# A change to a kernel

A Trainium2 kernel in raw Bass. Each change is traced through the code before it is run; then its result is given, and at the end why.

## The inputs

From the reference program:

~~~python
D_MODEL = 1024
BATCH = 1
SEQ = 256
DEPTH = 2
GDN_HEADS = D_MODEL // 256
GDN_DK = 128
GDN_DV = 128
GDN_CONV = 4
GDN_CHUNK = 64
MOBA_HEADS = D_MODEL // 128
MOBA_DH = 64
MOBA_BLOCK = 256
MOBA_TOPK = 3
MOBA_QCHUNK = 32
ROPE_DIMS = MOBA_DH // 4
ROPE_THETA = 500000.0
GDN_QK_W = GDN_HEADS * GDN_DK
GDN_V_W = GDN_HEADS * GDN_DV
MOBA_W = MOBA_HEADS * MOBA_DH
D_MIX = GDN_V_W + MOBA_W
IN_SPLITS = (GDN_QK_W, GDN_QK_W, GDN_V_W, GDN_HEADS, GDN_HEADS, GDN_V_W, MOBA_W, MOBA_W, MOBA_W)
N_IN = sum(IN_SPLITS)
D_FF = 256 * ((8 * D_MODEL // 3 + 255) // 256)
FFN_CONV = 3
DEEPNORM_ALPHA = (2 * DEPTH) ** 0.25
DEEPNORM_BETA = (8 * DEPTH) ** -0.25
LN_EPS = 1e-5
NORM_EPS = 1e-6
DEPTH_2 = 1
HEAD_DIM = 64
N_DIFF_HEADS = D_MODEL // 2 // (2 * HEAD_DIM)
DIFF_WIDTH = N_DIFF_HEADS * 2 * HEAD_DIM
N_DIL_HEADS = D_MODEL // 2 // HEAD_DIM
DIL_WIDTH = N_DIL_HEADS * HEAD_DIM
MIX_WIDTH = DIFF_WIDTH + DIL_WIDTH
DIL_PATTERNS = ((128, 1), (512, 4), (2048, 16))
def setup_inputs(seed=0):
    out = dict(first_inputs(seed))
    for name, value in second_inputs(seed + 1).items():
        if name != "x":
            out[name + "_2"] = value
    return out
def setup_inputs(seed=0):
    import zlib
    import numpy as np
    out = dict(_drawn_inputs(seed))
    spreads = {}
    factors = {'gdn_norm_g': 5.669,
     'ffn_conv_b': 5.227,
     'norm1_g_2': 2.776,
     'lam_q2_2': 5.885,
     'lam_k2_2': 4.862,
     'subln_g_2': 4.244,
     'norm2_g_2': 3.745,
     'norm_f_g_2': 2.871}
    for name, (base, spread) in spreads.items():
        noise = np.random.default_rng([zlib.crc32(name.encode()), seed]).standard_normal(out[name].shape)
        drawn = base * np.exp(spread * noise) if base else spread * noise
        out[name] = __import__('jax').numpy.asarray(drawn.astype(out[name].dtype))
    for name, factor in factors.items():
        out[name] = (out[name] * factor).astype(out[name].dtype)
    return out
~~~

## The kernel

This version passes the check below. Parts that the changes do not touch are left out, as marked.

~~~python
import numpy as np
from contextlib import ExitStack
import concourse.bass as bass
from concourse import mybir
F32 = mybir.dt.float32
U32 = mybir.dt.uint32
ACT = mybir.ActivationFunctionType
ALU = mybir.AluOpType
AX = mybir.AxisListType
P = 128
S = 256
T = S // P
D = 1024
KT = D // P
DEPTH = 2
H = 4
DK = 128
CHUNK = 64
FF = 2816
# ... lines 20 to 22 left out
NE, CAP = 16, 32
BUCKETS, BIAS_HEADS = 32, 12
# ... lines 25 to 29 left out
SBUF_FLOATS = 53200
# ... lines 31 to 43 left out
GU_RING = 4
HALF = FF // 2
HT = HALF // P
# ... lines 47 to 49 left out
UP_BANKS = (0, 1, 4, 5)
SECOND_BANKS = (0, 1, 4, 5, 4, 5, 4, 5, 4, 5, 4, 5)
# ... lines 52 to 58 stand in the diff
def constants():
    i = np.arange(P)[:, None]
    j = np.arange(P)[None, :]
    same = (i // CHUNK) == (j // CHUNK)
    neg = lambda ok: np.where(ok, 0.0, NEG)
    token, b = i % CHUNK, np.arange(CHUNK)[None, :]
    parts = {
# ... lines 66 to 83 left out
    for h in range(P // DH):
        for c in range(ROPE_HALF):
            a, b = h * DH + c, h * DH + ROPE_HALF + c
            cos[[a, b]] = np.cos(ang[:, c])
            sin[a], sin[b] = -np.sin(ang[:, c]), np.sin(ang[:, c])
    parts["cos"], parts["sin"] = cos, sin
    jj = np.arange(3 * P)[None, :]
# ... lines 91 to 98 stand in the diff
        cols += a.shape[1]
    return np.ascontiguousarray(np.concatenate([np.asarray(a, np.float32) for a in parts.values()], 1)), at
def bias_tables():
    rel = np.arange(-(S - 1), S + 1)
    n = np.abs(rel)
    half, exact = BUCKETS // 2, BUCKETS // 4
    nf = np.maximum(n, 1).astype(np.float32)
# ... lines 106 to 108 left out
    table = np.zeros((BUCKETS + 1, 2 * S), np.float32)
    table[bucket, np.arange(2 * S)] = 1.0
    table[BUCKETS] = np.where(count > 0, np.log(np.maximum(count, 1)), NEG)
# ... lines 112 to 127 left out
def build(nc, a, out, scratch, CAT):
    ctx = ExitStack()
    with ctx:
        free = SBUF_FLOATS
        arena = ctx.enter_context(nc.sbuf_tensor("arena", [P, free], F32))
        ps = [ctx.enter_context(nc.psum_tensor(f"bank{i}", [P, 512], F32)) for i in range(8)]
        sems = {}
        def sem(name):
            if name not in sems:
                sems[name] = ctx.enter_context(nc.semaphore(name))
            return sems[name]
        def at(l, name, k):
            return l * PER[name] + k
        class Region:
            def __init__(self, lo, hi):
                self.at, self.hi = lo, hi
            def take(self, *dims):
                n = int(np.prod(dims))
                assert self.at + n <= self.hi, (dims, self.at, n, self.hi)
                v = arena[:, self.at:self.at + n]
                self.at += n
                if len(dims) == 2:
                    v = v.rearrange("p (x y) -> p x y", y=dims[1])
                if len(dims) == 3:
                    v = v.rearrange("p (x y z) -> p x y z", y=dims[1], z=dims[2])
                if len(dims) == 4:
                    v = v.rearrange("p (x y z w) -> p x y z w", y=dims[1], z=dims[2], w=dims[3])
                return v
# ... lines 156 to 158 left out
        table = lambda name: const[:, CAT[name][0]:CAT[name][0] + CAT[name][1]]
        ident, ones = table("ident"), table("ones")
        ln_eps, norm_eps, subln_eps = (table("eps")[:, i:i + 1] for i in range(3))
        x = keep.take(T, D)
        xT = keep.take(KT, S)
        mixT = keep.take(KT, S)
# ... lines 165 to 172 left out
        gate_up_ring = Region(ring_at, free).take(GU_RING, 2, FF)
        down_region = Region(ring_at + GU_RING * 2 * FF, free)
        down_ring = [down_region.take(r, D) for _, r in DOWN_CHUNKS]
        after_experts_ring = down_region.at
        def slot(u, n=None):
# ... lines 178 to 213 left out
        att_probs_t = Region(kept_end, free).take(2, 4, S)
        out_square = q_squares.rearrange("p x y -> p (x y)").rearrange("p (x y) -> p x y", y=P)
        feed_forward = Region(kept_end, free)
        hidT = feed_forward.take(FT, S)
        ff_conv = feed_forward.take(3, 2, S)
        a_end = layer_scratch.at
# ... lines 220 to 245 stand in the diff
            v = c_tiny[:, second_tiny_at[0]:second_tiny_at[0] + n]
            second_tiny_at[0] += n
# ... lines 248 to 267 stand in the diff
            sp.dma_start(x[:, 0, :], a["x"][0, 0:P, :]).then_inc(sem("x_in0"), 16)
            sp.sem_inc(sem("rows_used"), ROW_UNITS)
# ... lines 270 to 281 left out
            def stream(l, u, halves, before=None):
                name, value = before or (used(l, u - RING) if u >= RING else used(l - 1, UNITS + u - RING))
                sp.wait_ge(sem(name), value)
                for to_, from_ in halves:
                    sp.dma_start(to_, from_).then_inc(sem(f"slot_in{u % RING}"), 16)
# ... lines 287 to 297 left out
            with sp.Fori(0, DEPTH) as l:
                name, value = used(l - 1, UNITS - RING)
                sp.wait_ge(sem(name), value)
# ... lines 301 to 303 left out
                for u, name in enumerate(UNITS_IN):
# ... lines 305 to 307 left out
                    if u == RING - 1:
                        sp.wait_ge(sem("x_rows"), at(l, "x_rows", 2))
                        c = a["gdn_conv_w"][bass.ds(l, 1)].rearrange("o j (t p) -> (o j t) p", p=P)
                        sp.dma_start(conv_rows[0:48, 0, :], c).then_inc(sem("conv_in"), 16)
                        f = a["ffn_conv_w"][bass.ds(l, 1)].rearrange("o j (t p) -> (o j t) p", p=P)
                        sp.dma_start(conv_rows[0:88, 1, :], f[0:88, :]).then_inc(sem("conv_in"), 16)
                        sp.dma_start(conv_rows[0:44, 2, :], f[88:132, :]).then_inc(sem("conv_in"), 8 * 2)
                        sp.dma_start(conv_rows[44:88, 2, :], a["ffn_conv_b"][bass.ds(l, 1)].rearrange("o (t p) -> (o t) p", p=P)).then_inc(sem("conv_in"), 16)
                        for i in range(2):
                            for to_, name_ in ((dt_bias, "gdn_dt_bias"), (a_log, "gdn_a_log")):
                                sp.dma_start(to_[CHUNK * i:CHUNK * i + CHUNK, :], a[name_][bass.ds(l, 1), i, :].broadcast_to([CHUNK, PAIRS])).then_inc(sem("small_in"), 16)
                        sp.dma_start(norm_gain, a["gdn_norm_g"][bass.ds(l, 1), :].rearrange("o p -> p o")).then_inc(sem("small_in"), 16)
                        sp.dma_start(ln_g, bcast(a["ln1_g"], l, D)).then_inc(sem("ln1_in"), 16)
                        sp.dma_start(ln_b, bcast(a["ln1_b"], l, D)).then_inc(sem("ln1_in"), 16)
                for i in range(2):
                    stream(l, U_OUT + i, rows(a["w_out"], l, 4 * i, 4, U_OUT + i))
                for i in range(11):
# ... lines 325 to 329 left out
                    if i == RING - 1:
                        sp.wait_ge(sem("x_rows"), at(l, "x_rows", 4))
                        sp.dma_start(ln_g, bcast(a["ln2_g"], l, D)).then_inc(sem("ln2_in"), 16)
                        sp.dma_start(ln_b, bcast(a["ln2_b"], l, D)).then_inc(sem("ln2_in"), 16)
# ... lines 334 to 338 left out
                stream(DEPTH, u, columns(a["w_in_2"], 0, c, 512, u), ("projected_2", 2 * (u - RING + 1)) if u >= RING else None)
            for i in range(2):
# ... lines 341 to 350 stand in the diff
                lo = j // D_RING * HALF + c0
# ... lines 352 to 374 stand in the diff
            stream_down(1, range(DOWNS))
            with sp.Fori(2, NE) as e:
                stream_gate_up(e, range(KT))
                stream_down(e, range(DOWNS))
            for t in range(T):
                sp.wait_ge(sem("final_rows"), t + 1)
                sp.dma_start(out[0, t * P:(t + 1) * P, :], x[:, t, :]).then_inc(sem("stored"), 16)
            sp.wait_ge(sem("stored"), 16 * T)
        @block.gpsimd
        def _(pool):
# ... lines 385 to 392 left out
            pool.dma_start(scratch.rearrange("h (p n) -> h p n", p=P), distance_bias[0:BIAS_HEADS, :].unsqueeze(1).broadcast_to([BIAS_HEADS, P, 2 * S])).then_inc(sem("bias_out"), 16)
            with pool.Fori(0, DEPTH) as l:
# ... lines 395 to 399 left out
                nc.gpsimd.tensor_tensor(att_q, att_q, q_swapped, ALU.add).then_inc(sem("q_rotated"), 1)
                pool.wait_ge(sem("rows_used"), l * ROW_UNITS + (ROW_UNITS + 1))
                pool.sem_inc(sem("gain_free"), 1)
                pool.dma_start(gain, a["norm1_g_2"].broadcast_to([P, D])).then_inc(sem("gain_in1"), 16)
            pool.wait_ge(sem("bias_out"), 16)
            for h in range(BIAS_HEADS):
                v = scratch[h:h + 1, P - 1:P - 1 + P * (2 * S - 1)].rearrange("o (p n) -> (o p) n", p=P)[:, 0:3 * P]
                pool.dma_start(bias12[:, h, :], v).then_inc(sem("bias_back"), 16)
            pool.dma_start(subln_gain, a["subln_g_2"].broadcast_to([P, P])).then_inc(sem("second_small_in"), 16)
# ... lines 409 to 414 stand in the diff
            pool.dma_start(gain, a["norm_f_g_2"].broadcast_to([P, D])).then_inc(sem("gain_in3"), 16)
        LAYER_PAIRS = [("causal", n) for n in range(4)]
# ... lines 417 to 430 left out
        def out_read(l, pairs, pi):
            kind = pairs[pi][0]
            done = sum(1 for k_, _ in pairs[:pi + 1] if k_ == kind)
            return (sem("diff_read"), done) if kind == "diff" else (sem("attended_read"), at(l, "attended_read", done))
        @block.tensor
        def _(pe):
            mm, tr = nc.tensor.matmul, nc.tensor.transpose
            def unit_in(l, u):
                r = u % RING
                halves = 1 if r == 0 else 0
                own = 0 if l is DEPTH else halves
                pe.wait_ge(sem(f"slot_in{r}"), l * (UNITS // RING * 32 - 16 * halves) + 32 * (u // RING + 1) - 16 * own)
# ... lines 443 to 460 left out
            def tokens(u, t, bank, half=None):
                w = slot(u, 512)
                for k in range(KT) if half is None else range(KT // 2 * half, KT // 2 * (half + 1)):
                    last = mm(ps[bank][:, :], xT[:, k, t * P:(t + 1) * P], w[:, k, :], start=(k == 0), stop=(k == KT - 1))
                return last
            def rows_product(l, lhsT, u0, tiles, ready, between=None, k_first=0):
                split = len(tiles) - 2
                done, K = 0, sum(tiles)
# ... lines 469 to 672 left out
                        pe.wait_ge(sem("squares"), at(l, "squares", 1))
# ... lines 674 to 836 left out
            def second_fill(i):
# ... lines 838 to 843 left out
                if i >= 16:
                    diff_mix_half(2 * (i - 16))
# ... lines 846 to 905 stand in the diff
                        last = tr(ps[HID_BANKS[b]][:, (m % 2) * P:(m % 2 + 1) * P], hidden[:, m, :], ident)
                    last.then_inc(sem("expert_hidden_transposed"), 1)
                for j in range(DOWNS):
                    half, b = j // D_RING, j % D_RING
                    c0, n = DOWN_CHUNKS[b]
                    if half == 0:
                        pe.wait_ge(sem("expert_hidden_copied"), e * 3 + c0 // 512 + 1)
                    pe.wait_ge(sem(f"d_in{b}"), e * 32 + 16 * (half + 1))
                    for r in range(n):
                        for q in range(4):
# ... lines 916 to 927 stand in the diff
        def _(act):
            f = nc.scalar.activation
            def copy_x1T(l, n):
                act.wait_ge(sem("x1_transposed"), at(l, "x1_transposed", 2 * n + 2))
                f(xT[:, 4:8, P:2 * P], ps[7][:, :].rearrange("p (x y) -> p x y", y=P), ACT.Copy).then_inc(sem("x1_copied"), 1)
            def attention(l, pairs, at_step={}):
                n = 2 * len(pairs)
                for i in range(n + 5):
# ... lines 936 to 944 left out
                    if 2 <= i < n + 2:
# ... lines 946 to 953 left out
                        f(PT[:, b // 2 % 2, 0:w:kts, (b % 2) * P:(b % 2 + 1) * P],
                          ps[transposed_bank(kind, b)][:, 0:w * P].rearrange("p (x y) -> p x y", y=P)[:, ::kts, :], ACT.Copy).then_inc(sem("probs_copied"), 1)
# ... lines 956 to 962 left out
            with act.Fori(0, DEPTH) as l:
# ... lines 964 to 971 left out
                def silu(i):
                    act.wait_ge(sem("convolved"), at(l, "convolved", i + 1))
                    v = qkv[:, CONV_CHANNELS[i]:CONV_CHANNELS[i] + 2, :]
                    if i in (2, 3):
                        to_ = v
                    else:
                        by_block = (key_blocks if i < 2 else value_blocks).rearrange("p (c g) i b -> p g i c b", g=PAIRS)
                        to_, v = by_block[:, i % 2], v.rearrange("p i (c b) -> p i c b", b=CHUNK)
# ... lines 980 to 1020 left out
                f(q_squares, qkv[:, 0:4, :], ACT.Square).then_inc(sem("squares"), 1)
# ... lines 1022 to 1068 left out
                def layer_norm_root(n, t):
                    act.wait_ge(sem("norm_stats"), at(l, "norm_stats", 2 * n + t + 1))
                    f(inv_std[:, t, :], mean_var[:, t, 1:2], ACT.Sqrt, bias=ln_eps).then_inc(sem("norm_root"), 1)
# ... lines 1072 to 1075 left out
                for j in range(FT + 1):
                    if j < FT:
# ... lines 1078 to 1080 left out
                        for gv in range(2):
                            c = gv * FT + j
                            last = f(ff_conv[:, j % 3, gv, :], ps[UP_BANKS[j % 4]][:, gv * S:(gv + 1) * S], ACT.Identity,
                                     scale=conv_w[:, 136 + c:137 + c], bias=conv_w[:, 180 + c:181 + c])
# ... lines 1085 to 1093 left out
                f(inv_rms[:, 0:1], sum_sq[:, 0:1], ACT.Sqrt, scale=1.0 / D, bias=norm_eps).then_inc(sem("first_rms_root"), 1)
                layer_norm_root(1, 1)
            L = DEPTH
            def rms(n, t):
                if n == 0:
                    act.wait_ge(sem("x_rows"), at(L, "x_rows", t + 1))
                elif n == 1:
# ... lines 1101 to 1108 stand in the diff
            copy_x1T(L, 0)
            def copy_projected(n):
# ... lines 1111 to 1114 left out
                f(d_, ps[SECOND_BANKS[n]][:, :], ACT.Copy).then_inc(sem("projected_2_read"), 1)
            act.wait_ge(sem("lambda_dots"), 1)
            f(lambda_parts[:, 2:4], lambda_parts[:, 0:2], ACT.Exp).then_inc(sem("lambda_exps"), 1)
            for n in range(4):
                copy_projected(n)
            def diff_roots():
                act.wait_ge(sem("diff_sums"), 1)
                f(lambda_parts, lambda_parts, ACT.Sqrt, scale=1.0 / P, bias=subln_eps).then_inc(sem("diff_root"), 1)
            def diff_mixed(t):
                act.wait_ge(sem("diff_transposed"), t + 1)
# ... lines 1125 to 1145 stand in the diff
                    f(expert_gate[0:64, c0:c0 + n], ps[b][0:64, 0:n], ACT.Silu).then_inc(sem("expert_silu"), 1)
                for b, (c0, n) in enumerate(PIECES):
# ... lines 1148 to 1153 stand in the diff
                last.then_inc(sem("expert_out"), 1)
            for t in range(T):
                rms(2, t)
        @block.vector
        def _(v):
            w = nc.vector
            def attention(l, pairs, at_step={}):
                n = 2 * len(pairs)
                for i in range(n + 5):
                    if i in at_step:
                        at_step[i]()
                    if i < n:
# ... lines 1166 to 1171 left out
                        for m in range(2):
                            if kind == "causal":
                                bias = table("causal")
                            else:
                                bias = bias12[:, pr if kind == "diff" else H + 2 * pr + m, :]
                            w.scalar_tensor_tensor(E[:, i % 4, m, 0:n_], ps[score_banks(kind, i)[m]][:, 0:n_], DH ** -0.5, bias[:, P - P * t:P - P * t + n_], ALU.mult, ALU.add)
                        v.drain()
                        w.tensor_reduce(neg_max[:, i % 4, :], E[:, i % 4, :, 0:n_], AX.X, ALU.max, negate=True).then_inc(sem("scores_biased"), 1)
# ... lines 1180 to 1251 left out
            with v.Fori(0, DEPTH) as l:
# ... lines 1253 to 1409 left out
                def partial(m):
                    v.wait_ge(sem("mix_partial"), at(l, "mix_partial", m + 1))
                    xs = x[:, m // 2, (m % 2) * 512:(m % 2 + 1) * 512]
                    w.scalar_tensor_tensor(xs, xs, ALPHA, ps[m % 2][:, :], ALU.mult, ALU.add).then_inc(sem("partial_added"), 1)
# ... lines 1414 to 1434 left out
            def rms(n, t, dst, done):
# ... lines 1436 to 1438 left out
                w.reciprocal(inv_rms[:, t:t + 1], inv_rms[:, t:t + 1])
                v.drain()
                w.scalar_tensor_tensor(dst[:, t, :], x[:, t, :], inv_rms[:, t:t + 1], gain, ALU.mult, ALU.mult).then_inc(sem(done), 1)
            L = DEPTH
# ... lines 1443 to 1449 stand in the diff
            v.drain()
            for n in range(2):
                last = w.tensor_reduce(lambda_parts[:, n:n + 1], lambda_vectors[:, 2 * n, :], AX.X, ALU.add)
# ... lines 1453 to 1458 left out
            v.wait_ge(sem("bias_back"), 16 * BIAS_HEADS)
            diff_sq = lambda_parts
            def diff_sums():
                squares = qaT.rearrange("p x y -> p (x y)")
# ... lines 1463 to 1466 left out
                w.tensor_reduce(diff_sq, squares.rearrange("p (a n) -> p a n", n=P), AX.X, ALU.add).then_inc(sem("diff_sums"), 1)
            def diff_scaled():
# ... lines 1469 to 1471 left out
                for t in range(T):
                    for h in range(H):
                        o_ = diff_out[:, t, h * P:(h + 1) * P]
                        last = w.scalar_tensor_tensor(o_, o_, diff_sq[:, 4 * t + h:4 * t + h + 1], subln_gain, ALU.mult, ALU.mult)
# ... lines 1476 to 1478 left out
                xs = x[:, m // 2, (m % 2) * 512:(m % 2 + 1) * 512]
                w.tensor_add(xs, xs, ps[4 + m % 2][:, :]).then_inc(sem("partial_added"), 1)
# ... lines 1481 to 1487 stand in the diff
                    v.wait_ge(sem("rows_used"), (DEPTH + 1) * ROW_UNITS + 2)
                for nh in range(2):
# ... lines 1490 to 1540 stand in the diff
                        m = 2 if odd == 0 or b < 2 else 1
                        if b < 2:
                            blocks = lambda y: y.rearrange("p (s n r) -> p r s n", n=P, r=2)[:, odd, :, :]
                        else:
# ... lines 1545 to 1550 stand in the diff
                last.then_inc(sem("expert_out"), 1)
                for t in range(T):
                    v.wait_ge(sem("expert_placed"), e * T + t + 1)
                    for nh in range(2):
# ... lines 1555 to 1563 stand in the diff
_INS = ["x", "w_in", "gdn_conv_w", "gdn_a_log", "gdn_dt_bias", "gdn_norm_g", "w_out", "ln1_g", "ln1_b", "w_up",
        "ffn_conv_w", "ffn_conv_b", "w_down", "ln2_g", "ln2_b", "norm1_g_2", "w_in_2", "lam_q1_2", "lam_k1_2",
        "lam_q2_2", "lam_k2_2", "subln_g_2", "w_out_2", "rel_bias_2", "norm2_g_2", "w_router_2", "w_gate_2",
        "w_up_2", "w_down_2", "norm_f_g_2"]
def kernel(**inputs):
    import concourse.bacc as bacc
    from concourse.bass_utils import run_bass_kernel_spmd
    nc = bacc.Bacc("TRN2", target_bir_lowering=False, num_devices=1)
# ... lines 1572 to 1577 stand in the diff
            v = np.ascontiguousarray(v.reshape(DEPTH, PAIRS, 2).transpose(0, 2, 1))
        arrays[name] = v.reshape(1, -1) if v.ndim == 1 else v
    a = {name: nc.dram_tensor("in_" + name, v.shape, mybir.dt.from_np(v.dtype), kind="ExternalInput").ap() for name, v in arrays.items()}
    out = nc.dram_tensor("out", (1, S, D), F32, kind="ExternalOutput").ap()
    scratch = nc.dram_tensor("bias_rows", (BIAS_HEADS, P * 2 * S), F32, kind="Internal").ap()
# ... lines 1583 to 1585 left out
~~~

## The check

Each version is built for the chip and then run in the instruction-level simulator with its race detector on. The run must end, and the outputs must be finite and agree with the reference within bounds. A version can fail by a data race, a semaphore race, a deadlock, NaN or inf, wrong values, a read of memory that it has not written, or a refusal by the build. The simulator fills memory that was never written with NaN and refuses most reads of bytes that still belong to an earlier tile.

## Change 1, to the kernel above

~~~diff
--- before.py
+++ after.py
@@ -52,7 +52,7 @@
 SECOND_FILL = {**{i: range(3 * i, 3 * i + 3) for i in range(8)}, 8: (24,), 9: (25,), 10: (26, 27), 11: (28, 29), 12: (30, 31)}
 SECOND_READS = {1: 4, 2: 5, 3: 6, 5: 7, 6: 8, 7: 9, 10: 10, 12: 11}
 AHEAD = 3
-XE_BANKS, FIRST = (3, 4, 6, 7), 4 * CAP
+EXTRA = GU_RING
 ROWS_BANKS = (2, 3, 6, 7)
 H2_BANKS = (0, 1, 4, 5)
 HID_BANKS, OUT_BANKS = (3, 4, 6), (6, 7, 3, 4)
@@ -91,8 +91,7 @@
     parts["causal"] = neg(jj <= i + P)
     parts["tok_row"] = np.broadcast_to(np.arange(S)[None, :], (P, S))
     parts["tok_col"] = np.concatenate([i, i + P], 1)
-    own = (np.arange(NE)[:, None] == (np.arange(NE * CAP) // CAP)[None, :]) * 1.0
-    parts["own"] = np.concatenate([own, np.zeros((P - NE, NE * CAP))])
+    parts["slot"] = np.broadcast_to((np.arange(P) % CAP)[None, :], (P, P))
     at, cols = {}, 0
     for name, a in parts.items():
         at[name] = (cols, a.shape[1])
@@ -220,26 +219,27 @@
         second_scratch = Region(after_experts_ring, free)
         normed_rows = second_scratch.take(T, D)
         gain = second_scratch.take(D)
-        chosen_x_t = second_scratch.take(KT, NE * CAP)
-        one_hot = second_scratch.take(T, NE * CAP)
         c_tiny = second_scratch.take(320)
-        c_end = second_scratch.at
+        bias12_at = second_scratch.at
+        out_quarters = second_scratch.take(D)
+        gate_up_extra = second_scratch.take(2, FF)
         second_attention = Region(after_ring, after_experts_ring)
         qaT, kaT, qdT, kdT = (second_attention.take(4, S) for _ in range(4))
         va, vd = second_attention.take(T, 512), second_attention.take(T, 512)
         scores_2 = second_attention.take(4, 2, S)
         probs_t_2 = second_attention.take(2, 4, S)
-        bias12 = Region(after_experts_ring + T * D + D, free).take(BIAS_HEADS, 3 * P)
+        bias12 = Region(bias12_at, free).take(BIAS_HEADS, 3 * P)
         diff_out = second_attention.take(T, 512)
-        bias_scratch = Region(max(c_end, a_end), free)
+        bias_scratch = Region(a_end, free)
         distance_bias, bucket_table, bucket_bias = bias_scratch.take(2 * S), bias_scratch.take(2 * S), bias_scratch.take(BIAS_HEADS)
         mix_flat = mixT.rearrange("p x y -> p (x y)")
         expert_gate = mix_flat[:, 0:HALF]
         expert_x = xT.rearrange("p x y -> p (x y)")[:, 0:KT * CAP].rearrange("p (k s) -> p k s", s=CAP)
         placing = xT.rearrange("p x y -> p (x y)")[:, 256:512]
         hidden_t = xT.rearrange("p x y -> p (x y)")[:, 512:512 + (HT + 1) * 64].rearrange("p (k s) -> p k s", s=64)
-        out_quarters = normed_rows.rearrange("p x y -> p (x y)")[:, D:2 * D]
-        hidden = normed_rows.rearrange("p x y -> p (x y)")[:, 0:6 * P].rearrange("p (m n) -> p m n", n=P)
+        hidden = xT.rearrange("p x y -> p (x y)")[:, 1280:1280 + 6 * P].rearrange("p (m n) -> p m n", n=P)
+        gathered = mix_flat[:, HALF:HALF + 256]
+        one_hot = mix_flat[:, HALF + 256:HALF + 512].rearrange("p (t n) -> p t n", n=P)
         second_tiny_at = [0]
         def second_tiny(*dims):
             n = int(np.prod(dims))
@@ -248,20 +248,17 @@
             assert second_tiny_at[0] <= 320
             return v if len(dims) == 1 else v.rearrange("p (x y) -> p x y", y=dims[1])
         router_w = second_tiny(KT, NE)
-        topidx = second_tiny(CAP)[0:NE, :].bitcast(U32)
+        router_gain = second_tiny(KT)
         sum_sq, inv_rms = second_tiny(T), second_tiny(T)
         neg_lambda = second_tiny(1)
         subln_gain = Region(second_attention.at, after_experts_ring).take(P)
         lambda_vectors = Region(second_attention.at + P, after_experts_ring).take(4, DH)
         lambda_parts = Region(second_attention.at + P + 256, after_experts_ring).take(8)
-        router, rmax, rsum = second_tiny(T, NE), second_tiny(T), second_tiny(T)
-        affT = one_hot.rearrange("p x y -> p (x y)")[0:NE, 0:S]
-        affW = one_hot.rearrange("p x y -> p (x y)")[0:NE, S:2 * S]
-        topv = chosen_x_t.rearrange("p x y -> p (x y)")[0:NE, 0:CAP]
-        topf = chosen_x_t.rearrange("p x y -> p (x y)")[0:NE, 64:64 + CAP]
-        spread = chosen_x_t.rearrange("p x y -> p (x y)")[0:NE, 512:1024]
-        rep = chosen_x_t.rearrange("p x y -> p (x y)")[0:NE, 1024:1280]
-        places, affinity = second_tiny(NE), second_tiny(NE)
+        router, rmax, rsum = second_tiny(T, NE + 1), second_tiny(T), second_tiny(T)
+        slots, chosen_pair, places = second_tiny(T, NE + 1), second_tiny(T, 2), second_tiny(2)
+        topv = second_tiny(8)[0:NE, :]
+        routing = xT.rearrange("p x y -> p (x y)")[0:NE, 1280:2048].rearrange("p (x y) -> p x y", y=S)
+        affT, affW, taken = (routing[:, i, :] for i in range(3))
         block = ctx.enter_context(nc.Block())
         @block.sync
         def _(sp):
@@ -341,10 +338,11 @@
                 stream(DEPTH, 6 + i, rows(a["w_out_2"], 0, 4 * (1 - i), 4, 6 + i), ("projected_2", 2 * (3 + i)))
             sp.sem_inc(sem("gate_up_free"), GU_RING)
             sp.sem_inc(sem("down_free"), D_RING)
-            def gate_up(e, k):
+            def gate_up(e, k, slot_):
+                to_ = gate_up_extra if slot_ == EXTRA else gate_up_ring[:, slot_]
                 for n, w in enumerate(("w_gate_2", "w_up_2")):
-                    sp.dma_start(gate_up_ring[:, k % GU_RING, n, :], a[w][0, bass.ds(e, 1), k * P:(k + 1) * P, :].rearrange("o p n -> (o p) n")
-                                 ).then_inc(sem(f"gu_in{k % GU_RING}"), 16)
+                    sp.dma_start(to_[:, n, :], a[w][0, bass.ds(e, 1), k * P:(k + 1) * P, :].rearrange("o p n -> (o p) n")
+                                 ).then_inc(sem(f"gu_in{slot_}"), 16)
             def down(e, j):
                 b = j % D_RING
                 c0, r = DOWN_CHUNKS[b]
@@ -352,23 +350,26 @@
                 sp.dma_start(down_ring[b].rearrange("p r n -> p (r n)"), a["w_down_2"][0, bass.ds(e, 1), lo:lo + r * P, :].rearrange("o (p r) n -> (o p) (r n)", p=P)
                              ).then_inc(sem(f"d_in{b}"), 16)
             sp.wait_ge(sem("projected_2"), 12)
-            gate_up(0, 0)
+            gate_up(0, 0, 0)
             sp.wait_ge(sem("attended"), at(DEPTH, "attended", 8))
-            gate_up(0, 3)
+            gate_up(0, 3, 3)
+            gate_up(0, 4, EXTRA)
             for k in range(D_RING):
                 down(0, k)
             sp.wait_ge(sem("rows_used"), (DEPTH + 1) * ROW_UNITS + 2)
-            gate_up(0, 1)
-            gate_up(0, 2)
+            gate_up(0, 1, 1)
+            gate_up(0, 2, 2)
             def stream_gate_up(e, ks):
                 for k in ks:
                     sp.wait_ge(sem("gate_up_free"), e * KT + k + 1)
-                    gate_up(e, k)
+                    gate_up(e, k, (k + GU_RING - 1) % GU_RING)
             def stream_down(e, ks):
                 for k in ks:
                     sp.wait_ge(sem("down_free"), e * DOWNS + k + 1)
                     down(e, k)
-            stream_gate_up(0, range(GU_RING, KT))
+            for k in range(GU_RING + 1, KT):
+                sp.wait_ge(sem("gate_up_free"), k)
+                gate_up(0, k, (k - 1) % GU_RING)
             stream_gate_up(1, range(0, 2))
             stream_down(0, range(D_RING, DOWNS))
             stream_gate_up(1, range(2, KT))
@@ -409,6 +410,7 @@
             for n, name in enumerate(("lam_q1_2", "lam_k1_2", "lam_q2_2", "lam_k2_2")):
                 pool.dma_start(lambda_vectors[:, n, :], a[name].broadcast_to([P, DH])).then_inc(sem("second_small_in"), 16)
             pool.dma_start(router_w, a["w_router_2"][0].rearrange("(k p) e -> p k e", p=P)).then_inc(sem("second_small_in"), 16)
+            pool.dma_start(router_gain, a["norm2_columns"]).then_inc(sem("second_small_in"), 16)
             pool.wait_ge(sem("h1_rows"), DEPTH + 1)
             pool.dma_start(gain, a["norm2_g_2"].broadcast_to([P, D])).then_inc(sem("gain_in2"), 16)
             pool.wait_ge(sem("h2_rows"), T)
@@ -846,60 +848,74 @@
                     diff_mix_half(2 * (i - 16) + 1)
             pe.wait_ge(sem("projected_2_read"), 3)
             attention(L, SECOND_PAIRS, {i: lambda i=i: second_fill(i) for i in range(20)})
+            def rows_transposed(t):
+                pe.wait_ge(sem("second_rows"), t + 1)
+                for kh in range(2):
+                    for k in range(4):
+                        last = tr(ps[H2_BANKS[2 * t + kh]][:, k * P:(k + 1) * P], x[:, t, (4 * kh + k) * P:(4 * kh + k + 1) * P], ident)
+                    last.then_inc(sem("h2_transposed"), 1)
+            def logits(t):
+                pe.wait_ge(sem("h2_copied"), 2 * t + 2)
+                for k in range(KT):
+                    last = mm(ps[2 + t][:, 0:NE], xT[:, k, t * P:(t + 1) * P], router_w[:, k, :], start=(k == 0), stop=(k == KT - 1))
+                last.then_inc(sem("logits"), 1)
             unit_in(L, 6)
             for t in range(T):
                 for k in range(4):
                     if t == 0:
                         pe.wait_ge(sem("attended_read"), at(L, "attended_read", k + 1))
+                    elif k == 1:
+                        rows_transposed(0)
+                    elif k == 3:
+                        logits(0)
                     for nh in range(2):
                         last = mm(ps[ROWS_BANKS[2 * t + nh]][:, :], mixT[:, 4 + k, t * P:(t + 1) * P], slot(6, 1024)[:, k, nh * 512:(nh + 1) * 512], start=(k == 0), stop=(k == 3))
                 last.then_inc(sem("rows_used" if t else "rows_t0"), 2 if t else 1)
+            rows_transposed(1)
+            logits(1)
             for t in range(T):
-                pe.wait_ge(sem("h2_rows"), t + 1)
-                for kh in range(2):
-                    for k in range(4):
-                        last = tr(ps[H2_BANKS[2 * t + kh]][:, k * P:(k + 1) * P], normed_rows[:, t, (4 * kh + k) * P:(4 * kh + k + 1) * P], ident)
-                    last.then_inc(sem("h2_transposed"), 1)
-                pe.wait_ge(sem("h2_copied"), 2 * t + 2)
-                for k in range(KT):
-                    last = mm(ps[2 + t][:, 0:NE], xT[:, k, t * P:(t + 1) * P], router_w[:, k, :], start=(k == 0), stop=(k == KT - 1))
-                last.then_inc(sem("logits"), 1)
-            pe.wait_ge(sem("affinities"), 1)
+                pe.wait_ge(sem("affinities"), t + 1)
+                tr(ps[6 + t][0:NE, t * P:(t + 1) * P], router[:, t, 0:NE], ident).then_inc(sem("affinities_transposed"), 1)
+            pe.wait_ge(sem("chosen"), 1)
             for t in range(T):
-                last = tr(ps[3][0:NE, t * P:(t + 1) * P], router[:, t, :], ident)
-            last.then_inc(sem("affinities_transposed"), 1)
-            pe.wait_ge(sem("chosen"), 1)
-            mm(ps[6][:, :], ones[0:NE, :], spread, start=True, stop=True)
-            mm(ps[7][:, 0:NE], rep[:, 0:P], ident[0:NE, 0:NE], start=True, stop=True)
-            mm(ps[7][:, NE:2 * NE], rep[:, P:2 * P], ident[0:NE, 0:NE], start=True, stop=True).then_inc(sem("choice_spread"), 1)
-            pe.wait_ge(sem("one_hot"), 1)
-            for k in range(KT):
+                last = tr(ps[7][:, NE * t:NE * t + NE], affW[:, t * P:(t + 1) * P], ident[0:NE, 0:NE])
+            last.then_inc(sem("slots_transposed"), 1)
+            def rows_gathered(done):
+                pe.wait_ge(sem("one_hot"), done)
                 for t in range(T):
-                    last = mm(ps[4 + k // 4][:, (k % 4) * P:(k % 4 + 1) * P], normed_rows[:, t, k * P:(k + 1) * P], one_hot[:, t, 0:FIRST], start=(t == 0), stop=(t == T - 1))
-                if k % 4 == 3:
-                    last.then_inc(sem("chosen_tokens"), 1)
-            def other_experts_tokens():
-                pe.wait_ge(sem("chosen_tokens_copied"), 2)
-                for k in range(KT):
-                    if k >= 4:
-                        pe.wait_ge(sem("chosen_tokens_copied"), 2 + k - 3)
-                    for t in range(T):
-                        last = mm(ps[XE_BANKS[k % 4]][:, 0:NE * CAP - FIRST], normed_rows[:, t, k * P:(k + 1) * P], one_hot[:, t, FIRST:NE * CAP], start=(t == 0), stop=(t == T - 1))
-                    last.then_inc(sem("chosen_tokens"), 1)
-            def expert(e, between=None):
+                    for q in range(4):
+                        last = mm(ps[7][32 * q:32 * q + 32, 0:256], one_hot[:, t, 32 * q:32 * q + 32], normed_rows[:, t, 256 * q:256 * q + 256], start=(t == 0), stop=(t == T - 1))
+                last.then_inc(sem("rows_gathered"), 1)
+                for t in range(T):
+                    last = mm(ps[2][:, 400:402], one_hot[:, t, :], chosen_pair[:, t, :], start=(t == 0), stop=(t == T - 1))
+                last.then_inc(sem("places_found"), 1)
+            def gathered_transposed(done):
+                pe.wait_ge(sem("gathered_copied"), done)
+                for h in range(2):
+                    last = tr(ps[7][:, 256 + h * P:256 + (h + 1) * P], gathered[:, h * P:(h + 1) * P], ident)
+                last.then_inc(sem("gathered_transposed"), 1)
+            pe.wait_ge(sem("h2_rows"), T)
+            rows_gathered(1)
+            gathered_transposed(1)
+            def expert(e, first=False):
                 pe.wait_ge(sem("expert_tokens"), e + 1)
                 for k in range(KT):
-                    if k == GU_RING and between:
-                        between()
-                    s_ = k % GU_RING
-                    pe.wait_ge(sem(f"gu_in{s_}"), e * (KT // GU_RING * 32) + 32 * (k // GU_RING + 1))
+                    if first and k == EXTRA:
+                        s_, weights = EXTRA, gate_up_extra
+                        pe.wait_ge(sem(f"gu_in{EXTRA}"), 32)
+                    elif first:
+                        n = k if k < EXTRA else k - 1
+                        s_, weights = n % GU_RING, gate_up_ring[:, n % GU_RING]
+                        pe.wait_ge(sem(f"gu_in{s_}"), 32 * (n // GU_RING + 1))
+                    else:
+                        n = k + GU_RING - 1
+                        s_, weights = n % GU_RING, gate_up_ring[:, n % GU_RING]
+                        pe.wait_ge(sem(f"gu_in{s_}"), e * (KT // GU_RING * 32) + 32 * (n // GU_RING))
                     for b, (c0, n) in enumerate(PIECES):
                         for q in range(4):
                             c = (q % 2) * HALF + c0
-                            last = mm(ps[b][32 * q:32 * q + 32, 0:n], expert_x[:, k, :], gate_up_ring[:, s_, q // 2, c:c + n], start=(k == 0), stop=(k == KT - 1))
+                            last = mm(ps[b][32 * q:32 * q + 32, 0:n], expert_x[:, k, :], weights[:, q // 2, c:c + n], start=(k == 0), stop=(k == KT - 1))
                     last.then_inc(sem("gate_up_free"), 1)
-                if between:
-                    pe.wait_ge(sem("chosen_tokens_copied"), 2 + KT)
                 for b, (c0, n) in enumerate(PIECES):
                     pe.wait_ge(sem("expert_hidden"), e * 3 + b + 1)
                     for m in (2 * b, 2 * b + 1):
@@ -916,12 +932,17 @@
                             last = mm(ps[5][32 * q:32 * q + 32, 0:256], hidden_t[:, c0 // P + r, 32 * half:32 * half + 32], down_ring[b][:, r, 256 * q:256 * q + 256],
                                       start=(j == 0 and r == 0), stop=(j == DOWNS - 1 and r == n - 1))
                     last.then_inc(sem("down_free"), 1)
+                    if j == 1:
+                        rows_gathered(e + 2)
+                    if j == 4:
+                        gathered_transposed(e + 2)
+                pe.wait_ge(sem("placing_ready"), e + 1)
                 pe.wait_ge(sem("expert_out"), 2 * e + 2)
                 for t in range(T):
                     for nh in range(2):
                         last = mm(ps[OUT_BANKS[2 * t + nh]][:, :], placing[:, t * P:(t + 1) * P], out_quarters[:, nh * 512:(nh + 1) * 512], start=True, stop=True)
                     last.then_inc(sem("expert_placed"), 1)
-            expert(0, other_experts_tokens)
+            expert(0, True)
             with pe.Fori(1, NE) as e:
                 expert(e)
         @block.scalar
@@ -1101,8 +1122,10 @@
                     act.wait_ge(sem("second_rows"), t + 1)
                 else:
                     act.wait_ge(sem("expert_added"), NE * T - T + t + 1)
-                squares = (xT if (n, t) == (1, 0) else mixT).rearrange("p x y -> p (x y)")[:, 0:D]
-                f(squares, x[:, t, :], ACT.Square, accum_out=sum_sq[:, t:t + 1])
+                f(normed_rows[:, t, :], x[:, t, :], ACT.Square, accum_out=sum_sq[:, t:t + 1])
+                if n == 1:
+                    act.wait_ge(sem("h2_transposed"), 2 * t + 1)
+                    f(xT[:, 0:4, t * P:(t + 1) * P], ps[H2_BANKS[2 * t]][:, :].rearrange("p (x y) -> p x y", y=P), ACT.Copy).then_inc(sem("h2_copied"), 1)
                 act.drain()
                 f(inv_rms[:, t:t + 1], sum_sq[:, t:t + 1], ACT.Sqrt, scale=1.0 / D, bias=norm_eps).then_inc(sem("rms_root"), 1 if n else 2)
             rms(0, 1)
@@ -1125,21 +1148,15 @@
                 f(mixT[:, 0:4, t * P:(t + 1) * P], ps[4 + t][:, :].rearrange("p (x y) -> p x y", y=P), ACT.Copy).then_inc(sem("diff_mixed"), 1)
             attention(L, SECOND_PAIRS, {i: lambda n=n: copy_projected(n) for i, n in SECOND_READS.items()}
                       | {13: diff_roots, 15: lambda: diff_mixed(0), 16: lambda: diff_mixed(1)})
+            def copy_gathered(done):
+                act.wait_ge(sem("rows_gathered"), done)
+                f(gathered, ps[7][:, 0:256], ACT.Copy).then_inc(sem("gathered_copied"), 1)
             for t in range(T):
                 rms(1, t)
-                for kh in range(2):
-                    act.wait_ge(sem("h2_transposed"), 2 * t + kh + 1)
-                    f(xT[:, 4 * kh:4 * kh + 4, t * P:(t + 1) * P], ps[H2_BANKS[2 * t + kh]][:, :].rearrange("p (x y) -> p x y", y=P), ACT.Copy).then_inc(sem("h2_copied"), 1)
-            act.wait_ge(sem("router_rows"), 1)
             for t in range(T):
-                last = f(router[:, t, :], router[:, t, :], ACT.Exp, bias=rmax[:, t:t + 1], accum_out=rsum[:, t:t + 1])
-            last.then_inc(sem("router_exps"), 1)
-            for i in range(2):
-                act.wait_ge(sem("chosen_tokens"), i + 1)
-                f(chosen_x_t[:, 4 * i:4 * i + 4, 0:FIRST], ps[4 + i][:, :].rearrange("p (x y) -> p x y", y=P), ACT.Copy).then_inc(sem("chosen_tokens_copied"), 1)
-            for k in range(KT):
-                act.wait_ge(sem("chosen_tokens"), 2 + k + 1)
-                f(chosen_x_t[:, k, FIRST:NE * CAP], ps[XE_BANKS[k % 4]][:, 0:NE * CAP - FIRST], ACT.Copy).then_inc(sem("chosen_tokens_copied"), 1)
+                act.wait_ge(sem("router_bias"), t + 1)
+                f(router[:, t, 0:NE], ps[2 + t][:, 0:NE], ACT.Exp, scale=inv_rms[:, t:t + 1], bias=rmax[:, t:t + 1], accum_out=rsum[:, t:t + 1]).then_inc(sem("router_exps"), 1)
+            copy_gathered(1)
             with act.Fori(0, NE) as e:
                 for b, (c0, n) in enumerate(PIECES):
                     act.wait_ge(sem("gate_up_free"), GU_RING + e * KT + KT)
@@ -1148,6 +1165,7 @@
                     act.wait_ge(sem("expert_hidden_transposed"), e * 3 + b + 1)
                     last = f(hidden_t[:, 4 * b:4 * b + 4, :], ps[HID_BANKS[b]][:, 0:S].rearrange("p (x y) -> p x y", y=64), ACT.Copy)
                     last.then_inc(sem("expert_hidden_copied"), 1)
+                copy_gathered(e + 2)
                 act.wait_ge(sem("down_free"), e * DOWNS + DOWNS + D_RING)
                 for q in range(2):
                     last = f(out_quarters[32 * q:32 * q + 32, 256 * q:256 * q + 256], ps[5][32 * q:32 * q + 32, 0:256], ACT.Copy)
@@ -1443,7 +1461,11 @@
             copy_x0T(at(L, "x0_transposed", 2))
             rms(0, 1, normed_rows, "h1_rows")
             copy_x1T(L, 0)
-            v.wait_ge(sem("second_small_in"), 96)
+            v.wait_ge(sem("second_small_in"), 112)
+            w.tensor_mul(router_w, router_w, router_gain.unsqueeze(2).broadcast_to([P, KT, NE]))
+            w.memset(slots[:, :, NE:NE + 1], -1.0)
+            w.memset(router[:, :, NE:NE + 1], 0.0)
+            w.tensor_copy(chosen_pair[:, :, 0], table("tok_col"))
             for n in range(2):
                 w.tensor_mul(lambda_vectors[:, 2 * n, :], lambda_vectors[:, 2 * n, :], lambda_vectors[:, 2 * n + 1, :])
             w.tensor_scalar(subln_gain, subln_gain, 1.0 - LAMBDA_INIT, None, ALU.mult)
@@ -1481,7 +1503,7 @@
             attention(L, SECOND_PAIRS, {13: diff_sums, 15: diff_scaled, 17: lambda: diff_partial(0), 18: lambda: diff_partial(1),
                                         19: lambda: diff_partial(2), 20: lambda: diff_partial(3)})
             v.drain()
-            for t in range(T):
+            def second_rows(t):
                 if t == 0:
                     v.wait_ge(sem("rows_t0"), at(L, "rows_t0", 1))
                 else:
@@ -1490,51 +1512,66 @@
                     xs = x[:, t, nh * 512:(nh + 1) * 512]
                     last = w.tensor_add(xs, xs, ps[ROWS_BANKS[2 * t + nh]][:, :])
                 last.then_inc(sem("second_rows"), 1)
-                v.drain()
+                v.wait_ge(sem("h2_transposed"), 2 * t + 2)
+                w.tensor_copy(xT[:, 4:8, t * P:(t + 1) * P], ps[H2_BANKS[2 * t + 1]][:, :].rearrange("p (x y) -> p x y", y=P)).then_inc(sem("h2_copied"), 1)
                 rms(1, t, normed_rows, "h2_rows")
+            def router_bias(t):
+                v.wait_ge(sem("logits"), t + 1)
+                w.tensor_reduce(rmax[:, t:t + 1], ps[2 + t][:, 0:NE], AX.X, ALU.max, negate=True)
+                v.drain()
+                w.tensor_mul(rmax[:, t:t + 1], rmax[:, t:t + 1], inv_rms[:, t:t + 1]).then_inc(sem("router_bias"), 1)
+            def affinities(t):
+                v.wait_ge(sem("router_exps"), t + 1)
+                w.reciprocal(rsum[:, t:t + 1], rsum[:, t:t + 1])
+                v.drain()
+                w.tensor_scalar(router[:, t, 0:NE], router[:, t, 0:NE], rsum[:, t:t + 1], None, ALU.mult).then_inc(sem("affinities"), 1)
+            second_rows(0)
+            router_bias(0)
+            second_rows(1)
+            router_bias(1)
+            affinities(0)
+            affinities(1)
             for t in range(T):
-                v.wait_ge(sem("logits"), t + 1)
-                lg = ps[2 + t][:, 0:NE]
-                w.tensor_copy(router[:, t, :], lg)
-                w.tensor_reduce(rmax[:, t:t + 1], lg, AX.X, ALU.max, negate=True)
-            v.drain().then_inc(sem("router_rows"), 1)
-            v.wait_ge(sem("router_exps"), 1)
-            w.reciprocal(rsum, rsum)
-            v.drain()
-            w.tensor_mul(router, router, rsum.unsqueeze(2).broadcast_to([P, T, NE])).then_inc(sem("affinities"), 1)
-            v.wait_ge(sem("affinities_transposed"), 1)
-            w.tensor_copy(affT, ps[3][0:NE, 0:S])
+                v.wait_ge(sem("affinities_transposed"), t + 1)
+                w.tensor_copy(affT[:, t * P:(t + 1) * P], ps[6 + t][0:NE, t * P:(t + 1) * P])
             v.drain()
             for r in range(CAP // 8):
                 cur = affT if r % 2 == 0 else affW
                 nxt = affW if r % 2 == 0 else affT
-                w.max(topv[:, 8 * r:8 * r + 8], cur)
-                v.drain()
-                w.max_index(topidx[:, 8 * r:8 * r + 8], topv[:, 8 * r:8 * r + 8], cur)
-                w.match_replace(nxt, topv[:, 8 * r:8 * r + 8], cur, -1.0)
-                v.drain()
-            w.tensor_copy(topf, topidx)
+                w.max(topv, cur)
+                v.drain()
+                w.match_replace(nxt, topv, cur, -1.0)
+                v.drain()
+            w.tensor_scalar(taken, affT, 0.0, None, ALU.is_lt)
             v.drain()
-            w.tensor_mul(spread.rearrange("p (e s) -> p e s", s=CAP), topf.unsqueeze(1).broadcast_to([NE, NE, CAP]), table("own")[0:NE, :].rearrange("p (e s) -> p e s", s=CAP))
-            w.tensor_copy(rep[:, 0:P].rearrange("p (q s) -> p q s", s=CAP), topf.unsqueeze(1).broadcast_to([NE, 4, CAP]))
-            w.tensor_copy(rep[:, P:2 * P].rearrange("p (q s) -> p q s", s=CAP), topv.unsqueeze(1).broadcast_to([NE, 4, CAP]))
+            w.tensor_tensor_scan(affW, taken, taken, 0.0, ALU.add, ALU.max)
+            v.drain()
+            w.tensor_mul(affW, affW, taken)
             v.drain().then_inc(sem("chosen"), 1)
-            v.wait_ge(sem("choice_spread"), 1)
-            for t in range(T):
-                last = w.tensor_scalar(one_hot[:, t, :], ps[6][:, :], table("tok_col")[:, t:t + 1], None, ALU.is_equal)
-            last.then_inc(sem("one_hot"), 1)
-            w.tensor_copy(places, ps[7][:, 0:NE])
-            w.tensor_copy(affinity, ps[7][:, NE:2 * NE])
+            v.wait_ge(sem("slots_transposed"), 1)
+            w.tensor_scalar(slots[:, :, 0:NE], ps[7][:, 0:T * NE].rearrange("p (t n) -> p t n", n=NE), -1.0, None, ALU.add)
             v.drain()
-            def expert(e, first=False):
-                v.wait_ge(sem("chosen_tokens_copied"), 2 if first else 2 + KT)
-                w.tensor_copy(expert_x, chosen_x_t[:, :, bass.ds(e * CAP, CAP)])
-                w.tensor_scalar(placing, table("tok_row"), places[:, bass.ds(e, 1)], affinity[:, bass.ds(e, 1)], ALU.is_equal, ALU.mult)
-                v.drain().then_inc(sem("expert_tokens"), 1)
-                if first:
-                    v.wait_ge(sem("chosen_tokens"), 2 + KT)
-                    w.memset(hidden[64:P, 5, :], 0.0)
-                    w.memset(out_quarters, 0.0)
+            def one_hot_rows(e):
+                w.tensor_copy(chosen_pair[:, :, 1:2], router[:, :, bass.ds(e, 1)])
+                for t in range(T):
+                    last = w.tensor_scalar(one_hot[:, t, :], table("slot"), slots[:, t, bass.ds(e, 1)], None, ALU.is_equal)
+                last.then_inc(sem("one_hot"), 1)
+            def tokens(done):
+                v.wait_ge(sem("places_found"), done)
+                w.tensor_copy(places, ps[2][:, 400:402])
+                v.wait_ge(sem("gathered_transposed"), done)
+                w.tensor_copy(expert_x.rearrange("p (q h) s -> p h q s", h=2), ps[7][:, 256:512].rearrange("p (h q s) -> p h q s", q=4, s=CAP)).then_inc(sem("expert_tokens"), 1)
+            def placing_ready():
+                v.drain()
+                w.tensor_scalar(placing, table("tok_row"), places[:, 0:1], places[:, 1:2], ALU.is_equal, ALU.mult).then_inc(sem("placing_ready"), 1)
+            one_hot_rows(0)
+            tokens(1)
+            placing_ready()
+            w.memset(hidden[64:P, 5, :], 0.0)
+            w.memset(out_quarters, 0.0)
+            v.drain()
+            def expert(e):
+                one_hot_rows(e + 1)
                 for b, (c0, n) in enumerate(PIECES):
                     v.wait_ge(sem("expert_silu"), e * 3 + b + 1)
                     for odd in range(2):
@@ -1545,6 +1582,7 @@
                             blocks = lambda y: y.rearrange("p (n r) -> p r n", r=3)[:, odd::2, :]
                         last = w.tensor_mul(hidden[64 * odd:64 * odd + 64, 2 * b:2 * b + m, :], blocks(expert_gate[0:64, c0:c0 + n]), blocks(ps[b][64:P, 0:n]))
                     last.then_inc(sem("expert_hidden"), 1)
+                tokens(e + 2)
                 v.wait_ge(sem("down_free"), e * DOWNS + DOWNS + D_RING)
                 for q in (2, 3):
                     last = w.tensor_copy(out_quarters[32 * q:32 * q + 32, 256 * q:256 * q + 256], ps[5][32 * q:32 * q + 32, 0:256])
@@ -1555,9 +1593,8 @@
                         xs = x[:, t, nh * 512:(nh + 1) * 512]
                         last = w.tensor_add(xs, xs, ps[OUT_BANKS[2 * t + nh]][:, :])
                     last.then_inc(sem("expert_added"), 1)
-                v.drain()
-            expert(0, True)
-            with v.Fori(1, NE) as e:
+                placing_ready()
+            with v.Fori(0, NE) as e:
                 expert(e)
             for t in range(T):
                 rms(2, t, x, "final_rows")
@@ -1572,6 +1609,7 @@
     consts, cat = constants()
     table, takes = bias_tables()
     arrays = {"consts": consts, "bias_table": table, "takes": takes}
+    arrays["norm2_columns"] = np.ascontiguousarray(np.asarray(inputs["norm2_g_2"]).reshape(KT, P).T)
     for name in _INS:
         v = np.ascontiguousarray(inputs[name])
         if name in ("gdn_dt_bias", "gdn_a_log"):
~~~

### Trace

1. Hunks in order.
- `XE_BANKS, FIRST` go and `EXTRA = GU_RING` = 4 comes. Table `own` (512 columns) becomes `slot` (128).
- `chosen_x_t` and the wide `one_hot` go. `bias12` moves behind `c_tiny`, and `out_quarters` and `gate_up_extra` share its bytes. `bias_scratch` starts at `a_end`. `hidden`, `routing`, `gathered` and `one_hot` move into `xT` and `mixT`.
- Tiny tensors gain `router_gain`, `slots`, `chosen_pair` and a smaller `topv`.
- SP loads k=4 of expert 0 into the extra slot, and later slots shift by 3.
- Pool gains one DMA.
- PE transposes `x`, takes logits early and gathers per expert in banks 7 and 2.
- ACT squares into `normed_rows`, copies half of each transpose and copies `gathered`.
- DVE scales `router_w`, builds slots with a scan and makes one-hots, tokens and placing per expert.
- The host adds `norm2_columns`.

2. Space. The tiny tensors are 128+8+2+2+1+34+2+2+34+4+2+8 = 227, below 320. `second_scratch` is now 2048+1024+320+1024+5632 = 10048 floats against 3072+4096+1024+320 = 8512, and the constants shrink by 384. Where the rings start is left out, so the total cannot be formed.

3. Can `bias_scratch` at `a_end` now overlap something live? `gain` and `sum_sq` are written inside layer 0. `bias12` itself is safe: pool has `pool.wait_ge(sem("bias_out"), 16)` before its DMAs. For `gain` and `sum_sq` the answer needs `a_end`, whose takes are left out. The printed lines show no overlap; this stays a residual risk.

4. Gate/up ring, expert 0. k=0..3 use slots 0..3 and wait for 32. k=4 uses slot 4 and waits `gu_in4` 32. k=5,6,7 give n=4,5,6, slots 0,1,2, and wait 64. SP reloads k=5 at `gate_up_free` 5 (4 + one consumed), so slot 0 is free; k=6 and k=7 follow alike.
Expert 1: k=0 goes to slot 3 at free 9 (five consumed, slot 3 was the fourth), and PE waits 64+0 = 64, the second load. k=1 goes to slot 0 at 10 (k=5 consumed), wait 96, third load. k=3 goes to slot 2 at 12, all eight consumed. k=4 goes to slot 3 at 13 and waits 96. k=5 has n=8 and waits 128.
Expert 15, k=0: 960, and slot 3 has had 1+2·14+1 = 30 loads, 960. The counts agree.

5. Extra slot against `bias12`. `gate_up(0, 4, EXTRA)` follows `attended` 8, the same wait that releases the down ring over the attention buffers. There are 12 bias heads: four diff and four dilated pairs, so 8 looks like the last pair. The increment is left out. `out_quarters` is cleared by DVE after its own attention reads.

6. Row phase. PE at t=1, k=1 waits `second_rows` 1. DVE gives it after `rows_t0`, which PE raised after t=0, so there is no cycle. Transposes go to banks 0 and 1. ACT waits `h2_transposed` 1 and reads bank 0; DVE waits 2 and reads bank 1. Can `h2_copied` reach 2 without both copies? Row 1 copies need `rows_transposed(1)`, issued after `logits(0)` passes its wait. So 2 means exactly both, and 4 means all.
`logits(0)` overwrites bank 2, whose row sum DVE read before raising `second_rows`. Rows for t=1 are in banks 6 and 7. `logits(1)` uses bank 3, also read by then.

7. Square into `normed_rows[:, t, :]`. DVE's scaled write comes behind `rms_root`, raised by a later ACT instruction after `act.drain()`. In the final pass ACT writes row 0 after `expert_added` 31; PE's last read of `normed_rows` (`rows_gathered(17)`) precedes `expert_placed`, which DVE awaited. Ordered.

8. Router arithmetic. `router_w` times gain column k·128+p matches `reshape(KT, P).T`. DMAs on `second_small_in` are 7, so 112. Logits lack 1/rms; `router_bias` makes −max·inv_rms after `rms(1, t)` took the reciprocal, and Exp uses `scale=inv_rms`, a legal pointer scale. ACT order is rms 0, rms 1, Exp 0, Exp 1; DVE order is rows 0, bias 0, rows 1, bias 1, affinities. Nothing waits backwards.

9. Affinity transposes use banks 6 and 7, after `affinities` raised behind DVE's reads of both. `affT`, `affW` and `taken` lie in `xT` 1280..2047; PE's reads of `xT` in the logits precede the transposes that DVE awaits.
The four rounds end in `affT` with −1 at 32 places. `taken` is 1 there, the scan computes (taken + state) max taken, a running count, and the product minus 1 gives slots 0..31 and −1 elsewhere. Each step has a drain; DVE needs a wait or an explicit drain for a same-engine read-after-write.

10. Gather layout. Quadrant q of bank 7 holds columns 256q..256q+255 for 32 slots; each quadrant's t=0 has `start`, which on trn2, as the Trainium skill's PSUM page says, clears bits only for the quadrants written. Transpose half h gives row 256q+128h+p, so k=2q+h, matching `(q h)`. `places` gets token and affinity on all 128 rows, since `slot` is p % 32. This matches the diagonal blocks of `out_quarters`.

11. Does the places product at bank 2, columns 400..401, harm the gate piece there? Its `start` clears the bank's bits, but the 384-column group is closed, and PE has passed `expert_hidden` for b=2, so ACT and DVE are done reading. The next expert writes bank 2 after `expert_tokens` e+2, raised after `places` is copied.

12. Bank 7 in a loop trip. PE gathers, ACT reads 0..255, PE waits `gathered_copied` and transposes, then DVE reads 256..511. PE's placing product into bank 7 waits `expert_out` 2e+2, whose DVE half follows `tokens(e + 2)`. The next gather follows `expert_hidden` of e+1, raised after DVE's adds. Closed on both sides.

13. Loop counts. Before the loop: `one_hot` 1, `expert_tokens` 1, `placing_ready` 1. Trip e=0 makes each 2; trip 7 makes 9; trip 15 makes 17 and asks index 16, where `slots` is −1 and `router` 0 by the memsets. Expert 15 waits 16. PE at j=4 waits for ACT, which copies after the three hidden copies PE already needed; no deadlock.
`placing` is rewritten after `expert_placed` for both rows, with a drain after `places`. `one_hot` and `chosen_pair` are rewritten after `places_found`.

14. Aliases. `hidden_t` is 512..1279 and `hidden` 1280..2047. The memset of `hidden[64:P, 5, :]` follows `slots_transposed`. `gathered` and `one_hot` lie at 1408..1919 of `mixT`, past `expert_gate`, and the output product's reads ended before `chosen`. `expert_x` is rewritten after PE's gate/up reads.

15. Weighing. No ordering, count or layout fault appears. The riskiest new access is the bank 7 reuse, closed by PE's wait on `expert_out` 2e+2. What remains is unseen placement: `a_end` and the arena total. The forecast is that the version should pass.

Verdict before the run: it passes the check (chance of passing: 79 in 100).

### Result

The version passed the check. It also gave the right result on a Trainium2 chip.

## Why change 1 passed

A near version failed with a data race:

~~~text
PsumBankConflict: PSUM bank conflict (core 0): PE WRITE(bank6) and the earlier DVE READ(bank6) both use PSUM bank 6, partitions 0-31, and nothing orders them: the earlier instruction is DVE instruction #829 and engine PE is only synchronized with DVE instructions through #828.
Prior Instruction I-5344 : DVE TensorCopy wait:S[affinities_transposed]>=1 out=[dt.float32@arena_set+5646:[[53200, 16], [1, 128]]] in=[dt.float32@bank6_set:[[512, 16], [1, 128]]] 
[cut]
~~~

From that version to this one:

~~~diff
--- before.py
+++ after.py
@@ -876,5 +876,5 @@
             for t in range(T):
                 pe.wait_ge(sem("affinities"), t + 1)
-                tr(ps[6][0:NE, t * P:(t + 1) * P], router[:, t, 0:NE], ident).then_inc(sem("affinities_transposed"), 1)
+                tr(ps[6 + t][0:NE, t * P:(t + 1) * P], router[:, t, 0:NE], ident).then_inc(sem("affinities_transposed"), 1)
             pe.wait_ge(sem("chosen"), 1)
             for t in range(T):
@@ -1534,5 +1534,5 @@
             for t in range(T):
                 v.wait_ge(sem("affinities_transposed"), t + 1)
-                w.tensor_copy(affT[:, t * P:(t + 1) * P], ps[6][0:NE, t * P:(t + 1) * P])
+                w.tensor_copy(affT[:, t * P:(t + 1) * P], ps[6 + t][0:NE, t * P:(t + 1) * P])
             v.drain()
             for r in range(CAP // 8):
~~~

The easiest place to break is the pair of affinity transposes. DVE issues `affinities(0)` and `affinities(1)` before its first copy into `affT`, so PE's wait on `affinities` 2 can pass while that copy still reads. Nothing makes the second transpose wait for the copy.

In the near version both transposes wrote `ps[6]`. The message names DVE's TensorCopy #829, which waits `affinities_transposed` >= 1, against a PE write to bank 6, with PE synchronized only through #828. The PE instruction is cut; it is likely the second `tr`.

Disjoint columns do not help. The Trainium skill's PSUM page gives the deciding rule: two engines may not touch one bank and quadrant together, whatever the address. `ps[6 + t]` puts the second write in bank 7 while DVE reads bank 6. PE's next write to bank 7, the slot transposes, follows `pe.wait_ge(sem("chosen"), 1)`, raised after both copies and a drain. Both banks were free at the start, because `second_rows(1)` read them before `affinities` rose.

The kernel before the change used bank 3 for both transposes, but incremented once after the second, so DVE read only when PE had finished. The version also gave the right result on a chip.

The trace in hindsight. Step 9 comes nearest the deciding place: it names banks 6 and 7 and shows them free beforehand, but never asks whether PE's second transpose meets DVE's first copy. Step 12 closes the later reuse of bank 7. Recounted and matching: 227 tiny floats, 10048 against 8512, waits of 64, 96, 128 and 960, 112 for seven DMAs, `expert_added` 31, and `hidden_t` ending at 1279.

Steps 2, 3 and 5 rest partly on left-out lines (ring start, `a_end`, the `attended` increment); step 11's 384 columns rest on left-out `PIECES`. The pass settles that the arena fits and that the check found no race there.

To carry over. When one completion increment after two PSUM writes is split into one per write, check whether the second write can run while the other engine reads the first result, and compare by bank and quadrant rather than by columns.
